# A change to a kernel

A Trainium2 kernel in raw Bass. Each change is traced through the code before it is run; then its result is given, and at the end why.

## The inputs

From the reference program:

~~~python
D_MODEL = 1024
BATCH = 1
SEQ = 512
DEPTH = 1
DEC_BATCH = 8
DEC_SEQ = 1
PAST_LEN = 2048
PAGE_SIZE = 128
N_META = 16
M_HEADS = 4
M_DK = D_MODEL // (2 * M_HEADS)
M_DV = D_MODEL // (2 * M_HEADS)
M_WIDTH = M_HEADS * M_DV
M_CHUNK = 64
A_HD = 64
A_HEADS = D_MODEL // (2 * A_HD)
A_KV_HEADS = 2
A_GROUP = A_HEADS // A_KV_HEADS
A_WIDTH = A_HEADS * A_HD
WINDOW = 128
A_BLOCK = 128
MIX_WIDTH = M_WIDTH + A_WIDTH
REL_BUCKETS = 32
REL_MAX_DIST = 128
N_EXPERTS = 32
TOP_K = 4
D_FF = D_MODEL
SWIGLU_LIMIT = 7.0
SWIGLU_ALPHA = 1.702
MOE_BLOCK = 256
DN_ALPHA = (2.0 * DEPTH) ** 0.25
DN_BETA = (8.0 * DEPTH) ** -0.25
LN_EPS = 1e-5
IN_WIDTHS = (M_HEADS * M_DK, M_HEADS * M_DK, M_WIDTH, M_WIDTH, M_HEADS, M_HEADS,
             A_WIDTH, A_KV_HEADS * A_HD, A_KV_HEADS * A_HD)
N_IN = sum(IN_WIDTHS)
F32 = jnp.float32
kernel_name = 'hymba_mlstm_swa_moe_decode_step'
~~~

The reference program's inputs, by name, type and shape:

~~~text
x_prompt: float32 [1, 512, 1024]
x_sample: float32 [8, 1, 1024]
cache_swa_k: float32 [1, 8, 128, 2, 64]
cache_swa_v: float32 [1, 8, 128, 2, 64]
state_mlstm_C: float32 [1, 8, 4, 128, 128]
state_mlstm_n: float32 [1, 8, 4, 128]
state_mlstm_m: float32 [1, 8, 4]
meta_tokens: float32 [16, 1024]
rel_bias: float32 [32, 8]
w_in: float32 [1, 1024, 2824]
b_igate: float32 [1, 4]
b_fgate: float32 [1, 4]
attn_sinks: float32 [1, 8]
g_mlstm_out: float32 [1, 512]
g_attn_out: float32 [1, 512]
w_out: float32 [1, 1024, 1024]
ln1_g: float32 [1, 1024]
ln1_b: float32 [1, 1024]
w_router: float32 [1, 1024, 32]
b_router: float32 [1, 32]
w_moe1: float32 [1, 32, 1024, 2048]
b_moe1: float32 [1, 32, 2048]
w_moe2: float32 [1, 32, 1024, 1024]
b_moe2: float32 [1, 32, 1024]
ln2_g: float32 [1, 1024]
ln2_b: float32 [1, 1024]
~~~

## The kernel

This version passes the check below. Parts that the changes do not touch are left out, as marked.

~~~python
from contextlib import ExitStack
import numpy as np
import concourse.bass as bass
from concourse import mybir
ALU = mybir.AluOpType
ACT = mybir.ActivationFunctionType
F32 = mybir.dt.float32
I32 = mybir.dt.int32
U32 = mybir.dt.uint32
AX = mybir.AxisListType.X
P = 128
D = 1024
KT = D // P
SEQ, NS, NM = 512, 8, 16
NT = SEQ // P
# ... lines 16 to 21 left out
E, TOPK = 32, 4
GROUPS = (3, 3, 2, 4, 2, 3, 2, 2)
# ... lines 24 to 31 stand in the diff
WIDE = GROUPS.index(4)
YUSE = (8, 8, 4, 1)
# ... lines 34 to 40 stand in the diff
ALPHA = 2.0 ** 0.25
EPS = 1e-5
TILES = (NT, 0, 1, 2, 3)
LIMIT, SWI = 7.0, 1.702
# ... lines 45 to 47 left out
LIST_SIZES = tuple(max(GROUPS[i::4]) for i in range(4))
# ... lines 49 to 57 left out
W2 = [[8, 9, 10, 11], [12, 13, 14, 15]]
SLOTS = 16
# ... lines 60 to 108 left out
def streamed(s):
    return sum(stream_incs(t) for t in range(s % STREAM, s + 1, STREAM))
# ... lines 111 to 113 left out
BEFORE = [sum(stream_incs(t) for t in range(s, N_STREAM, STREAM)) if s < STREAM else 0 for s in range(SLOTS)]
# ... lines 115 to 119 left out
def emptied(n, engine):
    return sum(u[3] == engine for u in PLAN[:n])
def unit_index(*key):
# ... lines 123 to 130 stand in the diff
    per = XUSE[i]
    return j * (16 * per) + 16 * (per * (a // ROUND) + use)
PRIME = 2
def scattered_before(j, a, g):
    use = sum(g < GROUPS[i] for i in range(a)) if a >= 0 else -(g < GROUPS[a])
    return j * (16 * YUSE[g]) + 16 * (PRIME + use)
class Chain:
    def __init__(self, eng, sem):
        self.eng, self.sem, self.count, self.base, self.start, self.per_round = eng, sem, {}, {}, {}, {}
    def __call__(self, ins, sem=None, wait=True):
        s = self.sem if sem is None else sem
        self.count[s.name] = self.count.get(s.name, 0) + 1
        ins.then_inc(s, 1)
        if wait:
            self.eng.wait_ge(s, self.base.get(s.name, 0) + self.count[s.name])
    def loop(self, per_round):
        self.start = {s.name: self.count.get(s.name, 0) for s, _ in per_round}
        self.per_round = {s.name: n for s, n in per_round}
    def start_round(self, rnd):
        self.count = dict(self.start)
        self.base = {k: rnd * n for k, n in self.per_round.items()}
    def end_loop(self, rounds):
        for k, n in self.per_round.items():
            self.count[k] += (rounds - 1) * n
        self.base = {}
    def end_round(self):
        assert self.count == {k: self.start[k] + n for k, n in self.per_round.items()}, (self.count, self.start)
def decoder_layer(nc, x_prompt, x_sample, cache_k, cache_v, st_C, st_n, st_m, meta, rel_bias, w_in, b_ig, b_fg,
                  sinks, g_m, g_a, w_out, ln1_g, ln1_b, w_router, b_router, w1, b1, w2, b2, ln2_g, ln2_b,
                  consts, rel_consts,
                  y_prompt, y_sample, kp_out, vp_out, Cp_out, np_out, mp_out, ks_out, vs_out, Cs_out, ns_out, ms_out):
    x1_dram = nc.dram_tensor("x1_rows", (NTOK, D), F32).ap()
    y_dram = nc.dram_tensor("expert_rows", (NTOK, D), F32).ap()
# ... lines 164 to 172 left out
    with ctx:
        def sb(name, n, dt=F32):
            return ctx.enter_context(nc.sbuf_tensor(name, [P, n], dt))
        def sem(name):
            return ctx.enter_context(nc.semaphore(name))
        ring = ctx.enter_context(nc.sbuf_tensor("ring", [P, RING, 2048], F32))
        X = ctx.enter_context(nc.sbuf_tensor("X", [P, NT + 1, D], F32))
        mix = ctx.enter_context(nc.sbuf_tensor("mix", [P, NT + 1, D], F32))
# ... lines 181 to 187 left out
        cst = ctx.enter_context(nc.sbuf_tensor("cst", [P, 4, P], F32))
        ident, strict, causal, ones = (cst[:, i, :] for i in range(4))
# ... lines 190 to 197 left out
        def chunk(s):
            return ring[:, s, :].rearrange("p (k n) -> p k n", k=KT)
        def rowpair(s):
            return slot(s).rearrange("p (k n) -> p k n", k=2)
        def slot(s):
            if s < RING:
                return ring[:, s, :]
            if s < RING + 2:
                return xT_t[:, 2048 * (s - RING):2048 * (s - RING) + 2048]
            return X[:, 2 * (s - RING - 2):2 * (s - RING - 2) + 2, :].rearrange("p t n -> p (t n)")
        xT = xT_t[:, :].rearrange("p (k n) -> p k n", k=KT)
# ... lines 209 to 217 left out
        wgp = ring[:, 10, 1584:1584 + 288].rearrange("p (k n) -> p k n", k=KT)
        wgs = ring[:, 10, 1872:1936].rearrange("p (k n) -> p k n", k=KT)
# ... lines 220 to 225 left out
        wr = xT_t[:, 4096:4352].rearrange("p (k n) -> p k n", k=KT)
        br = xT_t[:, 4352:4384]
        mixT = [qmT[:, :, :].rearrange("p h n -> p (h n)")[:, 1024 * i:1024 * (i + 1)].rearrange("p (k n) -> p k n", k=KT)
# ... lines 229 to 236 left out
        b1q, b1b = knf[:, 0:512], knf[:, 512:1024]
        mf = mix[:, :, :].rearrange("p t n -> p (t n)")
# ... lines 239 to 249 stand in the diff
        SUM = vf[:, 320:480].rearrange("p (t e) -> p t e", e=E)
        GT_ = vf[:, 480:640].rearrange("p (t e) -> p t e", e=E)
# ... lines 252 to 259 left out
        x1T = vf[:, 1472:2496].rearrange("p (k n) -> p k n", k=KT)
# ... lines 261 to 326 left out
        tabf = knf[0:1, 1024 + 2 * OVER * E:1024 + 2 * OVER * E + 2 * (AHEAD + OVER)].rearrange("p (c j) -> p c j", c=2)
        tabi = ctx.enter_context(nc.sbuf_tensor("tabi", [1, 2 * (AHEAD + OVER) + 1], I32))
        tab = tabi[:, 0:2 * (AHEAD + OVER)].rearrange("p (c j) -> p c j", c=2)
        n_extra = tabi[0:1, 2 * (AHEAD + OVER):2 * (AHEAD + OVER) + 1]
        PS = ctx.enter_context(nc.psum_tensor("PS", [P, 8, 512], F32))
        def bank(i):
            return PS[:, i, :]
# ... lines 334 to 339 left out
        unit_mm, unit_act, unit_dve, dve_chain, act_chain = (sem(n) for n in ("unit_mm", "unit_act", "unit_dve", "dve_chain", "act_chain"))
# ... lines 341 to 351 left out
        lg_mm, lg_done, iota_done, top_done = (sem(n) for n in ("lg_mm", "lg_done", "iota_done", "top_done"))
        gexp_done, sel_ready, rank_mm, order_ready, extra_ready = (sem(n) for n in ("gexp_done", "sel_ready", "rank_mm", "order_ready", "extra_ready"))
# ... lines 354 to 361 stand in the diff
        gt_mm, gt_cp, b2_mm, y_ready = (sem(n) for n in ("gt_mm", "gt_cp", "b2_mm", "y_ready"))
        y_first, x1_small = (sem(n) for n in ("y_first", "x1_small"))
# ... lines 364 to 367 left out
        steps = sem("steps")
        x_in = [sem(f"x_in{i}") for i in range(NT + 1)]
        slot_in = [sem(f"slot_in{i}") for i in range(SLOTS)]
# ... lines 371 to 374 left out
        def landed_w2(j, a, c):
            return j * 8 * ROUND + (BEFORE[W2[a % 2][c]] + 16 * (a // 2 + 1))
        @block.sync
        def _(sp):
# ... lines 379 to 382 left out
            sp.dma_start(chunk(0), w_in_v[:, :, kv_col:kv_col + CH]).then_inc(slot_in[0], 16)
# ... lines 384 to 388 left out
            for s, (kind, col) in enumerate(CHUNKS):
# ... lines 390 to 393 left out
                if kind != "a":
                    sp.dma_start(chunk(s % STREAM), w_in_v[:, :, col:col + CH]).then_inc(slot_in[s % STREAM], 16)
                else:
                    first = 2 * (s - 7)
                    for m in range(2):
                        for kv in range(2):
                            a = col + HD * (first + m + G * kv)
                            sp.dma_start(chunk(s % STREAM)[:, :, P * m + HD * kv:P * m + HD * kv + HD],
                                         w_in_v[:, :, a:a + HD]).then_inc(slot_in[s % STREAM], 16)
            sp.wait_ge(unit_mm, chunk_units(BAND_LOAD - STREAM))
            sp.wait_ge(relw_out, 16)
            sp.dma_start(band, band_dram.rearrange("h r c -> r h c")).then_inc(slot_in[BAND_LOAD % STREAM], 16)
# ... lines 406 to 410 left out
            for b in range(NS):
                if b >= 2:
                    sp.wait_ge(s_num, b - 1)
                sp.dma_start(KQ[b % 2].rearrange("p w n -> p (w n)"),
                             bass.AP(row_dram.tensor, 1024 * b, [[0, P], [1, 1024]])).then_inc(kq_in[b % 2], 16)
            sp.wait_ge(s_num, NS)
            for i in range(4):
                s = W_OUT + i
                sp.wait_ge(unit_mm, chunk_units(s - STREAM))
# ... lines 420 to 431 stand in the diff
            load_chunk(0, 0, W1[0])
            sp.wait_ge(at_out, 2 * NT)
# ... lines 434 to 438 left out
            for c in (1, 6, 7, 8, 9, 10, 11):
                load_chunk(0, c, (W1 + W2[0])[c])
# ... lines 441 to 443 left out
            for c in range(2):
                load_chunk(1, 8 + c, W2[1][c])
# ... lines 446 to 448 left out
            def load_list(e, a, m, first=None):
                n = GROUPS[a]
                src = table[bass.ds(e, 1), :, 0:n, :] if first is None else table[bass.ds(e, 1), :, bass.ds(first, n), :]
                sp.dma_start(raw[a].rearrange("p g w -> p (g w)"),
                             src.rearrange("e i g w -> e i (g w)").to_broadcast([4, 32, 4 * n])).then_inc(list_in[m % 2], 16)
            def expert_at(count):
                if isinstance(count, int) and count < FIXED:
                    return count
                return sp.value_load(tab[0:1, 0, bass.ds(count, 1)], min_val=0, max_val=E - 1)
            def first_used(j, a, k):
                b = a % ROUND
                if k == 7:
                    sp.wait_ge(l1_mm, first_group(j, a + 1))
                elif k >= EARLY[b]:
                    sp.wait_ge(chunk_used, j * (10 * ROUND) + (10 * a + k + 1))
                else:
                    sp.wait_ge(chunk_used, j * (10 * ROUND) + (10 * a - 2 + k))
                sp.sem_inc(steps, 1)
            def second_used(j, a, c):
                if c == 3:
                    sp.wait_ge(l2_mm, first_group(j, a + 1))
                else:
                    sp.wait_ge(chunk_used, j * (10 * ROUND) + (10 * a + 8 + EARLY[(a + 1) % ROUND] + c))
                sp.sem_inc(steps, 1)
            def expert_loads(j, a):
                n = j * ROUND + a
                left = E - 1 - n if isinstance(n, int) else ROUND
                if left >= 1:
                    e1 = expert_at(n + 1)
                    for k in range(EARLY[a], 8):
                        first_used(j, a, k)
                        load_chunk(e1, k, W1[k])
                        if k == EARLY[a]:
                            sp.wait_ge(b1_shuf, n + 1)
                            sp.sem_inc(steps, 1)
                            load_bias(e1)
                            if left >= 3:
                                sp.wait_ge(y_done, first_group(j, a) + 2)
                                sp.sem_inc(steps, 1)
# ... lines 488 to 498 left out
            for k in range(8):
                if k < KT - 1:
                    sp.wait_ge(chunk_used, k + 1)
                else:
                    sp.wait_ge(l1_mm, first_group(0, 1))
# ... lines 504 to 507 left out
            sp.wait_ge(b1_shuf, 1)
# ... lines 509 to 511 left out
            sp.wait_ge(idx_ready, 3)
            load_list(expert_at(3), 3, 3)
            for c in range(4):
                if c < 3:
                    sp.wait_ge(chunk_used, 8 + c)
                else:
                    sp.wait_ge(l2_mm, first_group(0, 1))
                load_chunk(third, 8 + c, W2[0][c])
            sp.wait_ge(chunk_used, 11)
# ... lines 521 to 529 left out
            n_over = sp.value_load(n_extra, min_val=0, max_val=OVER)
            with sp.Fori(0, OVER) as q:
                with sp.If(q < n_over):
                    sp.wait_ge(y_done, q * 4 + (PER * ROUNDS + 2))
                    sp.sem_inc(steps, 1)
                    sp.wait_ge(idx_ready, q + AHEAD)
                    sp.sem_inc(steps, 1)
                    e = expert_at(q + AHEAD)
                    load_list(e, WIDE, 0, sp.value_load(tab[0:1, 1, bass.ds(q + AHEAD, 1)], min_val=0, max_val=LISTG - 4))
                    sp.wait_ge(b1_shuf, q + E)
                    sp.sem_inc(steps, 1)
                    load_bias(e)
                    sp.wait_ge(l2_mm, q * 4 + PER * ROUNDS)
                    sp.sem_inc(steps, 1)
                    for c in range(12):
                        load_chunk(e, c, (W1 + W2[0])[c])
            sp.wait_ge(l2_mm, n_over * 4 + PER * ROUNDS)
            sp.sem_inc(steps, 1)
# ... lines 548 to 551 left out
            for b in range(4):
                sp.wait_ge(y_out[b], n_over * 16 + 16 * (ROUNDS * YUSE[b] + PRIME))
                sp.sem_inc(steps, 1)
            for b in XBUF[WIDE]:
                sp.wait_ge(xg_in[b], n_over * 16 + 16 * ROUNDS * XUSE[b])
                sp.sem_inc(steps, 1)
            for b in range(XBUF[WIDE][0]):
                sp.wait_ge(xg_in[b], 16 * ROUNDS * XUSE[b])
# ... lines 560 to 573 left out
        def _(pool):
# ... lines 575 to 583 left out
            with nc.allow_non_contiguous_dma(reason="a few small columns"):
# ... lines 585 to 589 left out
                dma(sinkb, bass.AP(sinks.tensor, 0, [[0, P], [1, HA]])).then_inc(gb_in, 16)
                for kv in range(2):
                    for b in range(NS):
                        r0 = 32 * kv + G * b
                        dma(sks[r0:r0 + G, 0:1], bass.AP(sinks.tensor, G * kv, [[1, G], [1, 1]])).then_inc(gb_in, 16)
# ... lines 595 to 604 left out
            dma(band_dram, bass.AP(relx.tensor, relx.offset + P - 1, [list(relx.ap[0]), [-1, P], [1, 2 * P]])).then_inc(relw_out, 16)
# ... lines 606 to 626 left out
            dma(br, bass.AP(b_router.tensor, 0, [[0, P], [1, E]])).then_inc(router_in, 16)
# ... lines 628 to 655 left out
            def list_tokens(i):
                tt = TILES[i]
                r = NS if small(tt) else P
                pool.wait_ge(place_ready, i + 1)
                for k in range(TOPK):
                    nc.gpsimd.indirect_dma_start(out=table_rows, out_offset=bass.IndirectOffsetOnAxis(
# ... lines 662 to 666 left out
            dma(lng, bass.AP(ln1_g.tensor, 0, [[0, P], [1, D]])).then_inc(ln_in, 16)
            dma(lnb, bass.AP(ln1_b.tensor, 0, [[0, P], [1, D]])).then_inc(ln_in, 16)
# ... lines 669 to 671 left out
            for i in range(NT + 1):
                norm_power(i)
                if i >= 2:
# ... lines 675 to 684 stand in the diff
                    nc.gpsimd.indirect_dma_start(out=xg[i], out_offset=None, in_=x1_blocks, in_offset=bass.IndirectOffsetOnAxis(
                        ap=lists[a][:, g, 0:1].bitcast(U32), axis=0), bounds_check=4 * NTOK - 1, oob_is_err=False).then_inc(xg_in[i], 16)
            pool.wait_ge(x1_small, 48)
            pool.wait_ge(x1_out, 32)
            gather(0, None, 0)
            list_tokens(NT)
            dma(lng, bass.AP(ln2_g.tensor, 0, [[0, P], [1, D]])).then_inc(ln_in, 16)
            dma(lnb, bass.AP(ln2_b.tensor, 0, [[0, P], [1, D]])).then_inc(ln_in, 16)
            def scatter(group, a, g, earlier):
# ... lines 694 to 697 left out
                pool.sem_inc(steps, 1)
                nc.gpsimd.indirect_dma_start(out=y_dram, out_offset=bass.IndirectOffsetOnAxis(
                    ap=lists[a][0:32, g, 1:2].bitcast(U32), axis=0), in_=ysb[g], in_offset=None,
                    compute_op=ALU.add, bounds_check=NTOK - 1, oob_is_err=False).then_inc(y_out[g], 16)
            gather(1, None, 1)
            pool.wait_ge(y_first, 32)
            pool.wait_ge(y_set, 16 * (NT - 1))
# ... lines 705 to 711 stand in the diff
                for a in range(ROUND):
                    expert_rows(j, a)
            for a in range(ROUND):
                expert_rows(ROUNDS - 1, a)
# ... lines 716 to 722 stand in the diff
                pool.wait_ge(z_sum, tt)
                nc.gpsimd.tensor_scalar(zneg[:, tt:tt + 1], zsum[:, tt:tt + 1], -1.0 / D, None, ALU.mult).then_inc(z_root, 1)
            def spread_of(tt):
                o = zsq[:, tt:tt + 1]
                pool.wait_ge(z_sq, tt)
                link(nc.gpsimd.tensor_scalar(o, o, 1.0 / D, EPS, ALU.mult, ALU.add))
# ... lines 729 to 744 left out
        def _(act):
            link = Chain(act, act_chain)
            def empty(kind, a, b):
# ... lines 748 to 753 left out
                if kind == "x":
                    r = rows_of(a)
                    ins = nc.scalar.copy(xT[:, 4 * b:4 * b + 4, cols_of(a)],
# ... lines 757 to 762 left out
                elif kind == "v":
                    ins = nc.scalar.copy(vaug[:, b, :].rearrange("p (h c) -> p h c", h=H)[:, :, 0:DV],
# ... lines 765 to 778 left out
            def empty_until(first, *key):
                last = unit_index(*key)
# ... lines 781 to 826 left out
            def turned_weights(i):
# ... lines 828 to 832 left out
                if i < 2:
                    nc.scalar.copy(PTa[0:SM, kk:kk + 8:2, :], v[0:SM, 0::2, :])
                    nc.scalar.copy(PTa[:, kk + 1:kk + 8:2, :], v[:, 1::2, :]).then_inc(at_pt, 1)
                else:
                    nc.scalar.copy(PTa[:, kk:kk + 8, :], v).then_inc(at_pt, 1)
# ... lines 838 to 872 left out
            for t in range(4):
                ins = nc.scalar.copy(sproj[:, 256 * t:256 * t + 256], bank(2)[32 * t:32 * t + NS, 0:256])
            ins.then_inc(sproj_cp, 1)
            def gates_turned(n):
                first, rows = ((0, 2 * E), (2 * E, E), (3 * E, E))[n]
                act.wait_ge(gt_mm, n + 2)
                nc.scalar.copy(GTT[first:first + rows, :], bank(4)[first:first + rows, 0:P]).then_inc(gt_cp, 1)
# ... lines 880 to 884 left out
            for i in range(NT + 1):
# ... lines 886 to 889 left out
                if i == NT:
                    act.wait_ge(x1_mm, NT + 1)
                    nc.scalar.copy(x1T, PS[:, 0:2, :].rearrange("p b (k n) -> p (b k) n", n=P)).then_inc(x1_cp, 1)
# ... lines 893 to 911 stand in the diff
                for t in range(4):
                    ins = nc.scalar.mul(ysb[g][:, 256 * t:256 * t + 256], bank(BANK0[a] + g)[32 * t:32 * t + 32, 0:256],
                                        raw[a][32 * t:32 * t + 32, g, 2:3])
# ... lines 915 to 927 stand in the diff
            def first_lists(numbers):
                for n in numbers:
                    e = n if n < FIXED else act.value_load(tab[0:1, 0, n:n + 1], min_val=0, max_val=E - 1)
                    act.dma_start(raw[n].rearrange("p g w -> p (g w)"), table[bass.ds(e, 1), :, 0:GROUPS[n], :].rearrange(
# ... lines 932 to 934 left out
            store_sums(1)
# ... lines 936 to 942 stand in the diff
            store_sums(4)
            act.wait_ge(order_ready, 1)
# ... lines 945 to 958 stand in the diff
            for a in range(1, ROUND):
                expert(0, a)
            with act.Fori(1, ROUNDS - 1) as j:
                for a in range(ROUND):
                    expert(j, a)
            for a in range(ROUND):
                expert(ROUNDS - 1, a)
            n_over = act.value_load(n_extra, min_val=0, max_val=OVER)
# ... lines 967 to 978 stand in the diff
            aside = PS[:, 0:2, :].rearrange("p b n -> p (b n)")
# ... lines 980 to 996 left out
            link(nc.scalar.copy(zvar, bank(7)[:, 1:2]), z_sum)
# ... lines 998 to 1000 left out
        def _(pe):
            mm, tr = nc.tensor.matmul, nc.tensor.transpose
# ... lines 1003 to 1006 left out
            def unit(kind, a, b):
# ... lines 1008 to 1010 left out
                if old is not None:
                    emptied_unit(*PLAN[old][:3])
                if kind == "x":
# ... lines 1014 to 1016 left out
                    for k in range(4):
                        ins = tr(dst[:, P * k:P * k + r], X[0:r, a, P * (4 * b + k):P * (4 * b + k) + P], ident[0:r, 0:r])
                elif kind in ("o", "kv", "v"):
                    pair = 1 if kind == "kv" else 2
                    if b == 0:
                        for c in range(a, a + pair):
                            pe.wait_ge(slot_in[c % STREAM], streamed(c))
# ... lines 1024 to 1042 left out
                elif kind in ("k", "q", "a"):
                    c, m = a // 2, a % 2
                    if m == 0 and b == 0:
                        pe.wait_ge(slot_in[c % STREAM], streamed(c))
# ... lines 1047 to 1128 left out
            def units_until(first, *key):
                last = unit_index(*key)
# ... lines 1131 to 1217 left out
            tr(bank(5)[0:H, 0:P], CT[:, :, DV], ident).then_inc(fin_mm, 1)
# ... lines 1219 to 1229 left out
            def project(i, half, part=range(KT)):
# ... lines 1231 to 1237 left out
                if small(TILES[i]):
                    for k in range(KT):
                        if k % 2 == 0:
                            pe.wait_ge(slot_in[(s0 + k // 2) % STREAM], streamed(s0 + k // 2))
# ... lines 1242 to 1252 left out
            def turn_x1(i):
# ... lines 1254 to 1256 left out
                if 0 < i < NT:
                    pe.wait_ge(lg_done, i)
                    pe.wait_ge(place_ready, i)
# ... lines 1260 to 1272 left out
            def rank_tokens(i):
# ... lines 1274 to 1276 left out
                if i:
                    pe.wait_ge(place_ready, i)
# ... lines 1279 to 1290 left out
            def turn_small_gates():
                pe.wait_ge(gt_ready, 1)
                mm(bank(7)[0:E, 64:64 + NS], GT_[0:NS, NT, :], ident[0:NS, 0:NS], start=True, stop=True).then_inc(gt_mm, 1)
# ... lines 1294 to 1313 left out
            for i in range(1, NT + 1):
# ... lines 1315 to 1321 left out
                project(i, 1, range(KT // 2))
                turn_x1(i - 1)
                project(i, 1, range(KT // 2, KT))
# ... lines 1325 to 1347 left out
            first_list(NT)
            pe.wait_ge(y_ready, 2)
# ... lines 1350 to 1365 stand in the diff
                    first_part(a, k, s, g)
# ... lines 1367 to 1385 stand in the diff
                    if g == 0 and f % 2 == 0:
# ... lines 1387 to 1393 stand in the diff
                ins.then_inc(l2_mm, 1)
            def expert(j, a):
                n, group, nxt = j * ROUND + a, first_group(j, a), (a + 1) % ROUND
                last = isinstance(n, int) and n == E - 1
                def ahead(k):
                    if not last and k < EARLY[nxt]:
# ... lines 1400 to 1425 stand in the diff
            mm(bank(5)[0:1, 0:E], tokid[0:E, 0:1], hot, start=True, stop=True).then_inc(order_mm, 1)
            mm(bank(5)[0:1, E:2 * E], rankc, ident[0:E, 0:E], start=True, stop=True).then_inc(order_mm, 1)
            for k in range(1, 5):
                first_product(0, k, W1[k], landed_w1(0, k))
            for k in range(5, KT):
                pe.wait_ge(slot_in[W1[k]], landed_w1(0, k))
# ... lines 1432 to 1448 stand in the diff
                expert(0, a)
            with pe.Fori(1, ROUNDS - 1) as j:
                for a in range(ROUND):
                    expert(j, a)
            for a in range(ROUND):
                expert(ROUNDS - 1, a)
            n_over = pe.value_load(n_extra, min_val=0, max_val=OVER)
# ... lines 1456 to 1474 stand in the diff
            mm(bank(7)[:, 0:1], row_mean, zsum[:, NT:NT + 1], start=True, stop=True).then_inc(z_mm, 1)
            pe.wait_ge(z_sq, 1)
            mm(bank(7)[:, 1:2], row_mean, zsq[:, NT:NT + 1], start=True, stop=True).then_inc(z_mm, 1)
        @block.vector
        def _(dve):
            V = nc.vector
            link = Chain(dve, dve_chain)
# ... lines 1482 to 1571 left out
            def empty_until(first, *key):
                last = unit_index(*key)
# ... lines 1574 to 1669 left out
            dve.sem_inc(s_abc, 1)
# ... lines 1671 to 1703 left out
            dve.wait_ge(slot_in[BAND_LOAD % STREAM], streamed(BAND_LOAD))
# ... lines 1705 to 1750 left out
            dve.sem_inc(s_att, 1)
# ... lines 1752 to 1835 left out
            def give_places(i):
# ... lines 1837 to 1843 left out
                link(V.scalar_tensor_tensor(place[0:r, tt, :], idxf[0:r, tt, :], 32.0 * LISTG, r4[0:r], ALU.mult, ALU.add), place_ready)
# ... lines 1845 to 1882 left out
                                            ALU.mult, ALU.add), y_ready)
            def settle_half(tt, b, half):
                z = X[:, tt, 512 * half:512 * half + 512]
                link(V.scalar_tensor_tensor(z, z, ALPHA, bank(b), ALU.mult, ALU.add), y_ready if half else None)
            gate_values(NT - 1)
            dve.wait_ge(x1_small, 48)
            dve.wait_ge(b2_mm, 1)
            settle_half(0, 2, 0)
# ... lines 1891 to 1901 left out
            link(V.tensor_tensor(lists[0], bank(5)[:, 0:2 * GROUPS[0]].rearrange("p (g w) -> p g w", w=2),
                                 caddg.unsqueeze(1).to_broadcast([P, GROUPS[0], 2]), ALU.add), idx_ready)
# ... lines 1904 to 1916 left out
            settle(NT, 0)
            link(V.tensor_scalar(keyg, keyr, keyc, None, ALU.is_gt))
            link(V.tensor_reduce(rankc, keyg, AX, ALU.add))
            link(V.tensor_scalar(hot, iota[0:E, :], rankc, None, ALU.is_equal), order_hot)
            link(V.memset(tab, 0))
            dve.wait_ge(b2_mm, 5)
            settle(3, 3)
            ids = iota[0:1, 0:E]
            order = tab[:, 0, 0:E].rearrange("p (i h o) -> p i h o", h=4, o=2)
# ... lines 1926 to 1934 left out
            def read_list(a, m, landed, placed):
                dve.wait_ge(list_in[m % 2], landed)
                for g in range(GROUPS[a]):
                    dve.wait_ge(y_out[g], placed[g])
                dve.sem_inc(steps, 1)
                link(V.tensor_tensor(lists[a], raw[a][:, :, 0:2], cadd.unsqueeze(1).to_broadcast([P, GROUPS[a], 2]), ALU.add),
                     idx_ready)
            def count_overflow():
# ... lines 1943 to 1957 left out
                to, tb = tabf[:, 0, AHEAD:AHEAD + OVER], tabf[:, 1, AHEAD:AHEAD + OVER]
# ... lines 1959 to 1970 left out
                link(V.tensor_copy(tab[:, :, AHEAD:AHEAD + OVER], tabf[:, :, AHEAD:AHEAD + OVER]))
                link(V.tensor_copy(n_extra, cum[:, E - 1:E]), extra_ready)
            def spread_bias(n):
# ... lines 1974 to 2007 stand in the diff
                for a in range(ROUND):
                    expert(j, a)
                link.end_round()
                dve.sem_inc(steps, 1)
# ... lines 2012 to 2024 stand in the diff
                    link.end_round()
                    dve.sem_inc(steps, 1)
# ... lines 2027 to 2054 left out
def constants():
    i = np.arange(P)
    c = np.concatenate([np.eye(P), i[:, None] < i[None, :], np.where(i[:, None] <= i[None, :], 0.0, NEG), np.ones((P, P)),
                        np.where(i[:, None] // 16 == i[None, :] // 16, 1.0 / D, 0.0)],
# ... lines 2059 to 2091 left out
~~~

## The check

Each version is built for the chip and then run in the instruction-level simulator with its race detector on. The run must end, and the outputs must be finite and agree with the reference within bounds. A version can fail by a data race, a semaphore race, a deadlock, NaN or inf, wrong values, a read of memory that it has not written, or a refusal by the build. The simulator fills memory that was never written with NaN and refuses most reads of bytes that still belong to an earlier tile.

## Change 1, to the kernel above

~~~diff
--- before.py
+++ after.py
@@ -24,8 +24,6 @@
 ROUND = len(GROUPS)
 FIRST = tuple(sum(GROUPS[:a]) for a in range(ROUND))
 PER = sum(GROUPS)
-FIRST_PAIR = tuple(sum((n + 1) // 2 for n in GROUPS[:a]) for a in range(ROUND))
-PAIRS = sum((n + 1) // 2 for n in GROUPS)
 ROUNDS = E // ROUND
 XBUF = ((0, 1, 2), (3, 4, 5), (0, 1), (2, 3, 4, 5), (0, 1), (2, 3, 4), (0, 1), (4, 5))
 XUSE = tuple(sum(i in b for b in XBUF) for i in range(6))
@@ -34,7 +32,6 @@
 AHEAD = E
 BANK0 = tuple(b[0] for b in XBUF)
 FIXED = 2
-TURN = 6
 EARLY = [1] * ROUND
 OVER = 22
 NTOK = SEQ + NS
@@ -123,8 +120,6 @@
     return [u[:3] for u in PLAN].index(key)
 def first_group(j, a):
     return j * PER + (PER * (a // ROUND) + FIRST[a % ROUND])
-def first_pair(j, a):
-    return j * PAIRS + (PAIRS * (a // ROUND) + FIRST_PAIR[a % ROUND])
 def gathered(j, a, g):
     i = XBUF[a % ROUND][g]
     use = sum(i in XBUF[b] for b in range(a % ROUND + 1))
@@ -239,11 +234,15 @@
         xg = [mf[:, 256 * i:256 * i + 256] for i in range(6)]
         xgT = [mf[:, 1536 + 256 * i:1792 + 256 * i] for i in range(6)]
         aT = [mf[:, 3072 + 256 * i:3328 + 256 * i] for i in range(2)]
+        def blocks(v):
+            return v.rearrange("p (b n) -> p b n", b=KT)
+        def every_eighth(v):
+            return v.rearrange("p (n b) -> p b n", b=KT)
         ysb = [mf[32 * i:32 * i + 32, 3584:4608] for i in range(4)]
         ht = mf[:, 4608:5120]
         qf = qmT[:, :, :].rearrange("p h n -> p (h n)")
         gt, sg = qf[:, 0:256], qf[:, 256:512]
-        lt = [qf[:, 512 + 256 * i:768 + 256 * i] for i in range(2)]
+        lt = qf[:, 512:768]
         vf = vaug[:, :, :].rearrange("p t n -> p (t n)")
         LG = vf[:, 0:160].rearrange("p (t e) -> p t e", e=E)
         SEL = vf[:, 160:320].rearrange("p (t e) -> p t e", e=E)
@@ -354,8 +353,8 @@
         place_ready, table_set, table_out, idx_ready = (sem(n) for n in ("place_ready", "table_set", "table_out", "idx_ready"))
         count_mm, order_hot, order_mm = (sem(n) for n in ("count_mm", "order_hot", "order_mm"))
         list_in = [sem("list_in0"), sem("list_in1")]
-        xt_mm, xt_ready, chunk_used, l1_mm = (sem(n) for n in ("xt_mm", "xt_ready", "chunk_used", "l1_mm"))
-        g_ready, sig_ready, a_ready, turn_mm, turn_ready = (sem(n) for n in ("g_ready", "sig_ready", "a_ready", "turn_mm", "turn_ready"))
+        xt_ready, chunk_used, l1_mm = (sem(n) for n in ("xt_ready", "chunk_used", "l1_mm"))
+        g_ready, sig_ready, turn_ready = (sem(n) for n in ("g_ready", "sig_ready", "turn_ready"))
         l2_mm, y_done, b1_shuf = (sem(n) for n in ("l2_mm", "y_done", "b1_shuf"))
         xg_in = [sem(f"xg_in{i}") for i in range(6)]
         y_out = [sem(f"y_out{i}") for i in range(4)]
@@ -420,12 +419,12 @@
                 sp.dma_start(rowpair(s % STREAM), w_out_v[:, 2 * i:2 * i + 2, :]).then_inc(slot_in[s % STREAM], 16)
             def load_chunk(e, c, s):
                 if c < 8:
-                    sp.dma_start(slot(s), w1[0, bass.ds(e, 1), P * c:P * c + P, :].rearrange(
+                    sp.dma_start(slot(s), w1[0, bass.ds(e, 1), c:D:KT, :].rearrange(
                         "e p n -> p (e n)")).then_inc(slot_in[s], 16)
                 else:
                     d = c - 8
-                    sp.dma_start(rowpair(s), w2[0, bass.ds(e, 1), 2 * P * d:2 * P * d + 2 * P, :].rearrange(
-                        "e (p k) n -> p (e k) n", k=2)).then_inc(slot_in[s], 16)
+                    sp.dma_start(rowpair(s), w2[0, bass.ds(e, 1), :, :].rearrange(
+                        "e (p k) n -> p (e k) n", k=KT)[:, 2 * d:2 * d + 2, :]).then_inc(slot_in[s], 16)
             def load_bias(e):
                 sp.dma_start(b1q[0:P:32, :], b1[0, bass.ds(e, 1), :].rearrange("e (t n) -> t (e n)", t=4)).then_inc(b1_in, 16)
             sp.wait_ge(unit_mm, chunk_units(10))
@@ -675,10 +674,10 @@
                     list_tokens(i - 2)
                 keep_rows(i)
             list_tokens(NT - 1)
-            def gather(count, xt_before, a):
+            def gather(count, turned, a):
                 pool.wait_ge(idx_ready, count + 1)
-                if xt_before is not None:
-                    pool.wait_ge(xt_mm, xt_before)
+                if turned is not None:
+                    pool.wait_ge(xt_ready, turned)
                 pool.sem_inc(steps, 1)
                 for g in range(GROUPS[a]):
                     i = XBUF[a][g]
@@ -705,7 +704,7 @@
             def expert_rows(j, a):
                 n = j * ROUND + a
                 if not (isinstance(n, int) and n + 2 >= E):
-                    gather(n + 2, first_pair(j, a + 1), (a + 2) % ROUND)
+                    gather(n + 2, first_group(j, a + 1), (a + 2) % ROUND)
                 for g in range(GROUPS[a]):
                     scatter(first_group(j, a), a, g, [scattered_before(j, a, b) for b in range(4)])
             with pool.Fori(0, ROUNDS - 1) as j:
@@ -716,7 +715,7 @@
             n_over = pool.value_load(n_extra, min_val=0, max_val=OVER)
             with pool.Fori(0, OVER) as q:
                 with pool.If(q < n_over):
-                    gather(q + AHEAD, q * 2 + PAIRS * ROUNDS, WIDE)
+                    gather(q + AHEAD, q * 4 + PER * ROUNDS, WIDE)
                     for g in range(GROUPS[WIDE]):
                         scatter(q * 4 + PER * ROUNDS, WIDE, g, [q * 16 + 16 * (ROUNDS * YUSE[b] + PRIME) for b in range(4)])
             def mean_of(tt):
@@ -893,19 +892,9 @@
                 act.wait_ge(top_done, i + 1)
                 nc.scalar.activation(gat[0:r, tt, :], top8[0:r, tt, 0:TOPK], ACT.Exp, bias=ntop[0:r, tt:tt + 1],
                                      accum_out=gsum[0:r, tt:tt + 1]).then_inc(gexp_done, 1)
-            def turned_tokens(pair, a):
-                for m in range(0, GROUPS[a], 2):
-                    act.wait_ge(xt_mm, pair + (m // 2 + 1))
-                    i, n = XBUF[a][m], 256 * min(2, GROUPS[a] - m)
-                    nc.scalar.copy(mf[:, 1536 + 256 * i:1536 + 256 * i + n], bank(6 + m // 2)[:, 0:n]).then_inc(xt_ready, 1)
             def sigmoid(group, g):
                 act.wait_ge(g_ready, group + (g + 1))
                 nc.scalar.activation(sg, gt, ACT.Sigmoid, scale=SWI).then_inc(sig_ready, 1)
-            def turned_activations(group, g):
-                act.wait_ge(turn_mm, group + (g + 1))
-                if g >= 2:
-                    act.wait_ge(l2_mm, group + (g - 1))
-                nc.scalar.copy(aT[g % 2], bank(6 + g % 2)[:, 0:256]).then_inc(turn_ready, 1)
             def weighted(group, a, g, free):
                 act.wait_ge(l2_mm, group + (g + 1))
                 act.wait_ge(y_out[g], free)
@@ -915,13 +904,10 @@
                 ins.then_inc(y_done, 1)
             def expert(j, a):
                 group = first_group(j, a)
-                if not (isinstance(j, int) and j * ROUND + a == E - 1):
-                    turned_tokens(first_pair(j, a + 1), (a + 1) % ROUND)
                 sigmoid(group, 0)
                 for g in range(GROUPS[a]):
                     if g + 1 < GROUPS[a]:
                         sigmoid(group, g + 1)
-                    turned_activations(group, g)
                     if g:
                         weighted(group, a, g - 1, scattered_before(j, a, g - 1))
                 weighted(group, a, GROUPS[a] - 1, scattered_before(j, a, GROUPS[a] - 1))
@@ -936,7 +922,6 @@
             store_sums(2)
             gates_turned(2)
             act.sem_inc(y_done, 2)
-            turned_tokens(0, 0)
             act.wait_ge(table_out, 16 * TOPK * (NT + 1))
             first_lists((0, 1))
             store_sums(3)
@@ -945,14 +930,10 @@
             first_lists((2,))
             def first_expert():
                 sigmoid(0, 0)
-                turned_activations(0, 0)
                 sigmoid(0, 1)
                 sigmoid(0, 2)
-                turned_activations(0, 1)
                 act.wait_ge(list_in[0], 32)
                 weighted(0, 0, 0, scattered_before(0, 0, 0))
-                turned_activations(0, 2)
-                turned_tokens(first_pair(0, 1), 1)
                 weighted(0, 0, 1, scattered_before(0, 0, 1))
                 weighted(0, 0, 2, scattered_before(0, 0, 2))
             first_expert()
@@ -967,12 +948,10 @@
             with act.Fori(0, OVER) as q:
                 with act.If(q < n_over):
                     group = q * 4 + PER * ROUNDS
-                    turned_tokens(q * 2 + PAIRS * ROUNDS, WIDE)
                     sigmoid(group, 0)
                     for g in range(4):
                         if g < 3:
                             sigmoid(group, g + 1)
-                        turned_activations(group, g)
                         if g:
                             weighted(group, WIDE, g - 1, q * 16 + 16 * (ROUNDS * YUSE[g - 1] + PRIME))
                     weighted(group, WIDE, 3, q * 16 + 16 * (ROUNDS * YUSE[3] + PRIME))
@@ -1350,16 +1329,6 @@
             second_biases(NT, 0, 0)
             second_biases(NT, 1, 1).then_inc(b2_mm, 1)
             turn_gates(2)
-            def turn_tokens(count, a, landed):
-                pe.wait_ge(idx_ready, count + 1)
-                for g in range(GROUPS[a]):
-                    i = XBUF[a][g]
-                    pe.wait_ge(xg_in[i], landed[g])
-                    for u in range(2):
-                        o = 256 * (g % 2) + P * u
-                        ins = tr(bank(6 + g // 2)[:, o:o + P], xg[i][:, P * u:P * u + P], ident)
-                    if g % 2 == 1 or g == GROUPS[a] - 1:
-                        ins.then_inc(xt_mm, 1)
             def first_product(a, k, s, arrived):
                 pe.wait_ge(slot_in[s], arrived)
                 for g in range(GROUPS[a]):
@@ -1367,19 +1336,12 @@
             def first_part(a, k, s, g):
                 for t in range(4):
                     ins = mm(bank(BANK0[a] + g)[32 * t:32 * t + 32, :],
-                             xgT[XBUF[a][g]][:, P * (k % 2) + 32 * (k // 2):P * (k % 2) + 32 * (k // 2) + 32],
+                             xgT[XBUF[a][g]][:, 32 * k:32 * k + 32],
                              slot(s)[:, 512 * t:512 * t + 512], start=(k == 0), stop=(k == KT - 1))
                 if k == KT - 1:
                     ins.then_inc(l1_mm, 1)
                 elif g == GROUPS[a] - 1:
                     ins.then_inc(chunk_used, 1)
-            def turn_activations(group, g):
-                pe.wait_ge(a_ready, group + (g + 1))
-                if g >= 2:
-                    pe.wait_ge(turn_ready, group + (g - 1))
-                for u in range(2):
-                    ins = tr(bank(6 + g % 2)[:, P * u:P * u + P], lt[g % 2][:, u::2], ident)
-                ins.then_inc(turn_mm, 1)
             def second_product(a, group, g, slots, arrived):
                 pe.wait_ge(turn_ready, group + (g + 1))
                 for f in range(KT):
@@ -1387,7 +1349,7 @@
                         pe.wait_ge(slot_in[slots[f // 2]], arrived[f // 2])
                     for t in range(4):
                         ins = mm(bank(BANK0[a] + g)[32 * t:32 * t + 32, 0:256],
-                                 aT[g % 2][:, P * (f % 2) + 32 * (f // 2):P * (f % 2) + 32 * (f // 2) + 32],
+                                 aT[g % 2][:, 32 * f:32 * f + 32],
                                  rowpair(slots[f // 2])[:, f % 2, 256 * t:256 * t + 256], start=(f == 0), stop=(f == KT - 1))
                     if g == GROUPS[a] - 1 and f % 2 == 1 and f < KT - 1:
                         ins.then_inc(chunk_used, 1)
@@ -1400,26 +1362,17 @@
                         first_product(nxt, k, W1[k], landed_w1(n + 1, k))
                 for k in range(EARLY[a], KT):
                     first_product(a, k, W1[k], landed_w1(n, k))
-                    if k == TURN and not last:
-                        turn_tokens(n + 1, nxt, [gathered(j, a + 1, g) for g in range(GROUPS[nxt])])
                 if not last:
-                    pe.wait_ge(xt_ready, first_pair(j, a + 2))
+                    pe.wait_ge(xt_ready, first_group(j, a + 2))
                     pe.wait_ge(y_done, group + 2)
-                ahead(0)
-                turn_activations(group, 0)
-                ahead(1)
-                turn_activations(group, 1)
+                for k in range(EARLY[nxt]):
+                    ahead(k)
                 for g in range(GROUPS[a]):
                     second_product(a, group, g, W2[a % 2], [landed_w2(j, a, c) for c in range(4)])
-                    if g + 2 < GROUPS[a]:
-                        ahead(g + 2)
-                        turn_activations(group, g + 2)
-            pe.wait_ge(place_ready, NT + 1)
-            turn_tokens(0, 0, [16] * GROUPS[0])
             pe.wait_ge(gt_cp, 4)
             second_biases(3, 3, 0)
             second_biases(3, 4, 1).then_inc(b2_mm, 1)
-            pe.wait_ge(xt_ready, 2)
+            pe.wait_ge(xt_ready, GROUPS[0])
             pe.wait_ge(y_ready, 4)
             first_product(0, 0, W1[0], landed_w1(0, 0))
             pe.wait_ge(order_hot, 1)
@@ -1432,17 +1385,10 @@
             for g in range(GROUPS[0]):
                 for k in range(5, KT):
                     first_part(0, k, W1[k], g)
-                if g == 1:
-                    turn_activations(0, 0)
-            turn_activations(0, 1)
             arrived = [landed_w2(0, 0, c) for c in range(4)]
-            second_product(0, 0, 0, W2[0], arrived)
-            turn_activations(0, 2)
-            second_product(0, 0, 1, W2[0], arrived)
-            pe.wait_ge(turn_ready, 3)
-            turn_tokens(1, 1, [gathered(0, 1, g) for g in range(GROUPS[1])])
-            second_product(0, 0, 2, W2[0], arrived)
-            pe.wait_ge(xt_ready, first_pair(0, 2))
+            for g in range(GROUPS[0]):
+                second_product(0, 0, g, W2[0], arrived)
+            pe.wait_ge(xt_ready, first_group(0, 2))
             pe.wait_ge(y_ready, NT + 1)
             first_product(1, 0, W1[0], landed_w1(1, 0))
             for a in range(1, ROUND):
@@ -1456,19 +1402,15 @@
             with pe.Fori(0, OVER) as q:
                 with pe.If(q < n_over):
                     group = q * 4 + PER * ROUNDS
-                    turn_tokens(q + AHEAD, WIDE, [q * 16 + 16 * (ROUNDS * XUSE[i] + 1) for i in XBUF[WIDE]])
-                    pe.wait_ge(xt_ready, q * 2 + (PAIRS * ROUNDS + 2))
+                    pe.wait_ge(xt_ready, q * 4 + (PER * ROUNDS + 4))
                     pe.wait_ge(y_done, group + 2)
                     extra = [q * 16 + (BEFORE[W1[k]] + 16 * (E + 1)) for k in range(KT)]
                     for k in range(KT):
                         first_product(WIDE, k, W1[k], extra[k])
-                    turn_activations(group, 0)
                     for g in range(4):
-                        if g < 3:
-                            turn_activations(group, g + 1)
                         second_product(WIDE, group, g, W2[0], [q * 16 + (BEFORE[W2[0][c]] + 16 * (E // 2 + 1)) for c in range(4)])
             pe.wait_ge(idx_ready, n_over + AHEAD)
-            pe.wait_ge(xt_ready, n_over * 2 + PAIRS * ROUNDS)
+            pe.wait_ge(xt_ready, n_over * 4 + PER * ROUNDS)
             pe.wait_ge(y_done, n_over * 4 + (PER * ROUNDS + 2))
             pe.wait_ge(z_in, 16 * (2 * NS + 1))
             pe.wait_ge(z_sum, 1)
@@ -1974,34 +1916,47 @@
                 dve.wait_ge(b1_in, n * 16 + 16)
                 dve.sem_inc(steps, 1)
                 link(V.stream_shuffle(b1b, b1q, [0] * 32), b1_shuf)
+            def turned_tokens(a, landed):
+                for g in range(GROUPS[a]):
+                    i = XBUF[a][g]
+                    dve.wait_ge(xg_in[i], landed[g])
+                    dve.sem_inc(steps, 1)
+                    link(V.transpose(blocks(xgT[i]), every_eighth(xg[i])), xt_ready)
             def activations(group, a, g):
                 dve.wait_ge(l1_mm, group + (g + 1))
                 link(V.tensor_tensor(ht, bank(BANK0[a] + g), b1b, ALU.add))
                 link(V.tensor_scalar(gt, ht[:, 0::2], LIMIT, None, ALU.min), g_ready)
+                link(V.tensor_scalar(lt, ht[:, 1::2], LIMIT, -LIMIT, ALU.min, ALU.max))
+                link(V.scalar_tensor_tensor(lt, lt, 1.0, gt, ALU.add, ALU.mult))
+                dve.wait_ge(sig_ready, group + (g + 1))
+                link(V.tensor_tensor(lt, lt, sg, ALU.mult))
                 if g >= 2:
-                    dve.wait_ge(turn_mm, group + (g - 1))
-                link(V.tensor_scalar(lt[g % 2], ht[:, 1::2], LIMIT, -LIMIT, ALU.min, ALU.max))
-                link(V.scalar_tensor_tensor(lt[g % 2], lt[g % 2], 1.0, gt, ALU.add, ALU.mult))
-                dve.wait_ge(sig_ready, group + (g + 1))
-                link(V.tensor_tensor(lt[g % 2], lt[g % 2], sg, ALU.mult), a_ready)
+                    dve.wait_ge(l2_mm, group + (g - 1))
+                link(V.transpose(blocks(aT[g % 2]), every_eighth(lt)), turn_ready)
             def expert(j, a):
                 n, group, ahead = j * ROUND + a, first_group(j, a), (a + 2) % ROUND
                 if not (isinstance(n, int) and n + 2 >= E):
                     read_list(ahead, a, j * 8 * ROUND + 16 * (1 + (a + 2) // 2),
                               [scattered_before(j, a - 1, g) for g in range(GROUPS[ahead])])
+                    turned_tokens((a + 1) % ROUND, [gathered(j, a + 1, g) for g in range(GROUPS[(a + 1) % ROUND])])
+                elif n + 1 < E:
+                    turned_tokens(a + 1, [gathered(j, a + 1, g) for g in range(GROUPS[a + 1])])
                 spread_bias(n)
                 for g in range(GROUPS[a]):
                     activations(group, a, g)
+            turned_tokens(0, [16] * GROUPS[0])
             spread_bias(0)
             read_list(1, 1, 16, [16 * PRIME] * 4)
             activations(0, 0, 0)
             activations(0, 0, 1)
+            turned_tokens(1, [gathered(0, 1, g) for g in range(GROUPS[1])])
             read_list(2, 0, 32, [16 * PRIME] * 4)
             activations(0, 0, 2)
             count_overflow()
             for a in range(1, ROUND):
                 expert(0, a)
-            link.loop([(dve_chain, 3 * PER), (idx_ready, ROUND), (b1_shuf, ROUND), (g_ready, PER), (a_ready, PER)])
+            link.loop([(dve_chain, 4 * PER), (idx_ready, ROUND), (b1_shuf, ROUND), (g_ready, PER), (turn_ready, PER),
+                       (xt_ready, PER)])
             link.start = {k: v - link.per_round[k] for k, v in link.start.items()}
             with dve.Fori(1, ROUNDS - 1) as j:
                 link.start_round(j)
@@ -2012,13 +1967,14 @@
             link.end_loop(ROUNDS - 1)
             for a in range(ROUND):
                 expert(ROUNDS - 1, a)
-            link.loop([(dve_chain, 12), (idx_ready, 1), (b1_shuf, 1), (g_ready, 4), (a_ready, 4)])
+            link.loop([(dve_chain, 16), (idx_ready, 1), (b1_shuf, 1), (g_ready, 4), (turn_ready, 4), (xt_ready, 4)])
             n_over = dve.value_load(n_extra, min_val=0, max_val=OVER)
             with dve.Fori(0, OVER) as q:
                 with dve.If(q < n_over):
                     link.start_round(q)
                     read_list(WIDE, 0, q * 16 + 16 * (AHEAD // 2 + 1),
                               [q * 16 + 16 * (ROUNDS * YUSE[g] + PRIME) for g in range(4)])
+                    turned_tokens(WIDE, [q * 16 + 16 * (ROUNDS * XUSE[i] + 1) for i in XBUF[WIDE]])
                     spread_bias(q + E)
                     for g in range(4):
                         activations(q * 4 + PER * ROUNDS, WIDE, g)
~~~

### Trace

1. Hunks, in order.
- `FIRST_PAIR`, `PAIRS`, `TURN` and `first_pair` go.
- Views: `blocks` and `every_eighth` are new, and `lt` becomes one 256-column buffer.
- Semaphores `xt_mm`, `a_ready` and `turn_mm` go.
- Sync: `load_chunk` reads w1 rows `c:D:KT` and w2 rows by `(p k)`, k=8.
- Pool: `gather` waits on `xt_ready`, counted in groups.
- Scalar: both PSUM-to-SBUF turning copies go.
- Tensor: `turn_tokens` and `turn_activations` go, with banks 6 and 7 as their target. The operand slices become `32 * k` and `32 * f`. The `place_ready` wait goes, and the `xt_ready` waits count groups.
- Vector: 32×32 transposes fill `xgT` and `aT`, incrementing `xt_ready` and `turn_ready`. The loop counts change.

2. Does the new layout contract the right rows? Partition 32t+i of `xg` holds 256-column quarter t of token i, as the list broadcast to `[4, 32, ...]` and the 256-wide `xg` suggest. `every_eighth` gives block b the columns 8n+b. By the Trainium skill's page on VectorE, its transpose works in independent 32×32 blocks. So output partition 32t+n, column 32b+i holds feature 256t+8n+b = 8p+b. `load_chunk` puts w1 row 8p+c on partition p for chunk c. With k=0 that pairs 8p with 8p, and with k=7 it pairs 8p+7 with 8p+7. The first product agrees.

3. The second product: `bank[32t+i]` holds hidden columns 512t to 512t+511, and the even/odd split leaves activation 256t+m. The transpose places activation 8p+b in block b. `"e (p k) n -> p (e k) n", k=KT` sliced `2 * d:2 * d + 2` puts row 8p+2d+r in pair element r, and the matmul takes f//2 and f%2. The row is 8p+f on both sides. Shapes are [128, 8, 32] in and out, all in SBUF and fp32. Both operands start at partition 0.

4. Can `gather` overwrite an `xg` still being read? For j=0, a=1 it fetches expert 3 into buffers 2 to 5 after `xt_ready >= first_group(0, 2)` = 6. That means experts 0 and 1 (3+3 groups) are transposed. Expert 2's buffers, 0 and 1, are disjoint from 2 to 5. At the wrap, a=7 fetches expert 1's set (3,4,5) while (0,1,2) is pending, again disjoint. The last prior reader of 4 and 5 is expert 7's own transpose, which that count includes.

5. Can the vector engine overwrite an `xgT` that TensorE reads? In `expert(j, a)`, `turned_tokens` for n+1 follows the activations of n-1, each of which waited `l1_mm` for its group. Neighbouring experts use disjoint buffers, so all earlier readers are finished. For `aT[g % 2]`, g=2 waits `l2_mm >= group + 1`, the finish of g=0. For g=0 of the next expert, `l1_mm` of that expert comes on TensorE after the previous expert's second products, since chunks k>=1 follow them, and TensorE matmuls complete in program order. `lt` has one engine as reader and writer, with `link` waiting each time. `sg` for g+1 is written after `g_ready` of g+1, which the vector engine issues after its multiply of g.

6. Loop counts. `activations` has six links: `ht` on the chain, `gt` on `g_ready`, clamp, multiply and the `sg` product on the chain, then `turn_ready`. That is 4 chain increments per group, so 4·PER, and 16 in the overflow loop. `xt_ready` gets PER per round: 3+2+4+2+3+2+2+3 = 21 = PER. The counts match. In the last round, a=6 takes the `elif` and a=7 turns nothing, so `xt_ready` ends at 84 = PER·ROUNDS, the number the overflow code starts from.

7. The start-up order changed most, because the engine that produces `xt_ready` changed. TensorE's printed sequence is:
`second_biases(3, 4, 1).then_inc(b2_mm, 1)`
`pe.wait_ge(xt_ready, GROUPS[0])`, i.e. 3
`pe.wait_ge(y_ready, 4)`
`first_product(0, 0, ...)`
`pe.wait_ge(order_hot, 1)`
then the two matmuls that end in `.then_inc(order_mm, 1)`.
So neither `order_mm` increment can occur until `xt_ready` is 3.

8. Who raises `xt_ready` to 3? The only increment left is in the vector engine's `turned_tokens`. Its first call is `turned_tokens(0, [16] * GROUPS[0])`, just before `spread_bias(0)`. That call stands after `settle(3, 3)`, after `order = tab[:, 0, 0:E]...` and after the omitted lines 1926 to 1934. Formerly the scalar engine raised it, in `turned_tokens(0, 0)` placed ahead of `act.wait_ge(order_ready, 1)`, with TensorE transposes that needed no vector step there.

9. Must the vector engine wait for `order_mm` before that call? Those nine lines are not printed, so the placement has to come from printed ones. The scalar engine waits `order_ready >= 1`, then loads expert 2's number from `tab`, and only then runs `first_expert`, whose first line is `sigmoid(0, 0)`. The vector engine's `activations(0, 0, 0)` waits `sig_ready >= 1`, which that sigmoid gives. So `order_ready` must come before `activations(0, 0, 0)`. After the omitted lines and before it stand only `turned_tokens(0)`, `spread_bias(0)` and `read_list(1, ...)`, none of which touches `order_ready`. `count_overflow()` runs later. `tab` is cleared by the vector engine, and the `order` view is made in its block, directly before the omitted lines. The sort order itself comes from `mm(bank(5)[0:1, 0:E], tokid[0:E, 0:1], hot, ...)`, so its consumer needs `order_mm`. GpSimd cannot be that consumer, as it cannot read PSUM.

10. Could another path break the cycle? The `hot` link on `order_hot` precedes `settle(3, 3)`, so TensorE's later wait is met; that edge is harmless. `settle(3, 3)` needs `b2_mm` 5, which TensorE gives before its `xt_ready` wait, so that passes too. The remaining edge is the closed one: the vector engine waits for `order_mm` before `turned_tokens(0)`, and TensorE waits for `xt_ready` 3 before the matmuls that increment `order_mm`. Both queues run in program order and neither gets past.

11. Remaining places. The removed `place_ready` wait protected banks 6 and 7 from turning writes that no longer exist. The overflow block's `xt_ready` target q·4+88 (PER·ROUNDS+4) is met by `turned_tokens(WIDE)`, which raises 84 to 88 for q=0. Nothing further is found there.

12. Weighing: layout, buffer reuse and loop counts hold. The start-up cycle is independent of timing and is met before any expert's matmul. It rests on the `order_mm` wait lying in the omitted vector lines, to which the printed `order_ready` and `sig_ready` chain confines it. The forecast is a deadlock at the first expert, with TensorE at `xt_ready` and the vector engine at `order_mm`.

Verdict before the run: it deadlocks (chance of passing: 10 in 100).

### Result

The version deadlocked.

~~~text
DeadlockException: Deadlock detected!
simulate(): machine quiescent with 12 timeline(s) still parked — deadlock:
  Core 0: DVE waits for PE, PE waits for DVE.
  The program has branches, so an instruction said to be still to come may never run.
  Core 0: DVE is stuck at I-12566 (TensorCopy, kernel.py:1870): order_mm (Sem189) is 0 and must be >= 2. PE I-6567 (Matmult, kernel.py:1379) would add 1, but comes 13 instructions after I-6553, where PE is stuck; 1 more instruction would add to it.
  Core 0: PE is stuck at I-6553 (EventSemaphore, just before kernel.py:1338): xt_ready (Sem192) is 0 and must be >= 3. DVE I-12582 (StreamTranspose, kernel.py:1924) would add 1, but comes 8 instructions after I-12566, where DVE is stuck; 66 more instructions would add to it.
  Core 0: PL is stuck at I-3641 (EventSemaphore, just before kernel.py:684): idx_ready (Sem186) is 1 and must be >= 2
~~~

## Trying a fix

Step 10 found this cycle: DVE needs `order_mm` 2 and has 0, while PE, 13 instructions before its first increment, needs `xt_ready` 3 and has 0. A repair must remove one edge; issuing the two order matmuls first keeps the vector transposes where they are.

~~~diff
--- before.py
+++ after.py
@@ -1373,10 +1373,10 @@
             second_biases(3, 3, 0)
             second_biases(3, 4, 1).then_inc(b2_mm, 1)
-            pe.wait_ge(xt_ready, GROUPS[0])
             pe.wait_ge(y_ready, 4)
-            first_product(0, 0, W1[0], landed_w1(0, 0))
             pe.wait_ge(order_hot, 1)
             mm(bank(5)[0:1, 0:E], tokid[0:E, 0:1], hot, start=True, stop=True).then_inc(order_mm, 1)
             mm(bank(5)[0:1, E:2 * E], rankc, ident[0:E, 0:E], start=True, stop=True).then_inc(order_mm, 1)
+            pe.wait_ge(xt_ready, GROUPS[0])
+            first_product(0, 0, W1[0], landed_w1(0, 0))
             for k in range(1, 5):
                 first_product(0, k, W1[k], landed_w1(0, k))
~~~

The vector engine signals `order_hot` before it reaches its `order_mm` wait, so both matmuls can run without `xt_ready`. It then reaches `turned_tokens(0, ...)` and raises `xt_ready` to 3 before the first product. No count changes, and bank 5 is disjoint from expert 0's banks. The remaining risk is an omitted buffer alias that relied on the old order, or a later fault hidden by the early stop; both look smaller than the closed cycle. Chance of passing: 86 in 100.

The patched version passed the check.

The pass confirms that TensorE's two order matmuls can run before its `xt_ready` wait, and that with the cycle gone the rest of the change passes the simulator's check; the patched version was not run on a chip. The patch cures the fault. It gives up starting `first_product(0, 0, ...)` ahead of the `order_hot` wait and those matmuls. The vector engine's first `turned_tokens` call is another place to mend. No run tested the hunks singly.

## Why change 1 failed

Two in-order instruction streams must not each wait for an increment that stands behind the other's wait. The Trainium skill's page on hangs names unsatisfiable semaphore waits as a cause, so a chip would hang too.

Before the change TensorE also waited on `xt_ready` ahead of the order matmuls. The scalar engine's `turned_tokens(0, 0)` met that wait, ahead of `act.wait_ge(order_ready, 1)`, so it did not depend on them.

The trace in hindsight. The forecast was right, and by the real cause. Steps 7 to 9 decided it. Step 9 inferred the `order_mm` wait from left-out lines through the printed `order_ready` and `sig_ready` chain, and the message confirms it.

Step 8 errs in "TensorE transposes that needed no vector step there": the old code waited for `place_ready` NT + 1 = 5 and `idx_ready` 1. The vector engine's links raise both, before the blocked point.

Step 11's claim that the removed `place_ready` wait guarded banks 6 and 7 rests on left-out lines. The counts in step 6 recompute: 21 per round, 84 in all, 4 chain links per group. The patched version's pass supports steps 2 to 6 for the paths it ran; how many overflow trips ran is not shown.

To carry over. When a semaphore's increments move to another engine, list every wait that stands before the new increment in that engine's stream, and check that none needs, directly or through other engines, an increment issued behind the consumer's own wait.
